# A change to a kernel

A Trainium2 kernel in raw Bass. Each change is traced through the code before it is run; then its result is given, and at the end why.

## The inputs

From the reference program:

~~~python
D_MODEL = 1024
BATCH = 1
SEQ = 128
DEPTH = 2
DEC_BATCH = 1
DEC_SEQ = 512
PAST_LEN = 128
GRID_W = 64
HEAD_DIM = 64
A_HEADS = 6
A_KV = 2
A_GRP = A_HEADS // A_KV
C_HEADS = 6
C_KV = 2
C_GRP = C_HEADS // C_KV
B_GROUPS = 4
B_GROUP_CH = 64
B_WIDTH = B_GROUPS * B_GROUP_CH
A_Q = A_HEADS * HEAD_DIM
A_KVW = A_KV * HEAD_DIM
C_Q = C_HEADS * HEAD_DIM
C_KVW = C_KV * HEAD_DIM
N_BRANCH = 3
WINDOW = 128
BLOCK = 128
CHUNK = 128
N_EXPERTS = 16
EXPERT_FF = 1024
CAP_FACTOR = 2
ROPE_THETA = 10000.0
ROPE_FREQS = HEAD_DIM // 4
EPS = 1e-6
SPLIT_SIZES = (A_Q, A_KVW, A_KVW, B_WIDTH, B_WIDTH, C_Q, C_KVW, C_KVW, N_BRANCH * D_MODEL)
SPLIT_IDX = tuple(int(i) for i in np.cumsum(SPLIT_SIZES)[:-1])
IN_WIDTH = sum(SPLIT_SIZES)
kernel_name = 'hybrid_diffusion_prefix_step'
_drawn_inputs = setup_inputs
def setup_inputs(seed: int = 0) -> dict:
    key = jax.random.key(seed)
    ks = iter(jax.random.split(key, 40))
    def nrm(shape, scale=1.0):
        return jax.random.normal(next(ks), shape, jnp.float32) * scale
    def gain(shape):
        return 1.0 + nrm(shape, 0.02)
    D, E, F = D_MODEL, N_EXPERTS, EXPERT_FF
    return {
        'x_prompt': nrm((BATCH, SEQ, D)),
        'x_sample': nrm((DEC_BATCH, DEC_SEQ, D)),
        'cache_a_k': nrm((DEC_BATCH, DEPTH, PAST_LEN, A_KV, HEAD_DIM)),
        'cache_a_v': nrm((DEC_BATCH, DEPTH, PAST_LEN, A_KV, HEAD_DIM)),
        'cache_c_k': nrm((DEC_BATCH, DEPTH, PAST_LEN, C_KV, HEAD_DIM)),
        'cache_c_v': nrm((DEC_BATCH, DEPTH, PAST_LEN, C_KV, HEAD_DIM)),
        'c': nrm((DEC_BATCH, D)),
        'c_ctx': nrm((D,)),
        'norm1_g': gain((DEPTH, D)),
        'w_mod': nrm((DEPTH, D, 6 * D), 0.5 * D ** -0.5),
        'b_mod': nrm((DEPTH, 6 * D), 0.01),
        'w_in': nrm((DEPTH, D, IN_WIDTH), D ** -0.5),
        'a_q_norm': gain((DEPTH, HEAD_DIM)),
        'a_k_norm': gain((DEPTH, HEAD_DIM)),
        'a_sink': nrm((DEPTH, A_HEADS), 0.5),
        'b_v_norm': gain((DEPTH, B_WIDTH)),
        'b_ws': nrm((DEPTH, B_GROUPS, CHUNK, CHUNK), CHUNK ** -0.5),
        'b_bs': gain((DEPTH, B_GROUPS, CHUNK)),
        'c_q_norm': gain((DEPTH, HEAD_DIM)),
        'c_k_norm': gain((DEPTH, HEAD_DIM)),
        'w_a_o': nrm((DEPTH, A_Q, D), A_Q ** -0.5),
        'w_b_o': nrm((DEPTH, B_WIDTH, D), B_WIDTH ** -0.5),
        'w_c_o': nrm((DEPTH, C_Q, D), C_Q ** -0.5),
        'w_out': nrm((DEPTH, D, D), D ** -0.5),
        'norm2_g': gain((DEPTH, D)),
        'w_router': nrm((DEPTH, D, E), D ** -0.5),
        'b_router': nrm((DEPTH, E), 0.01),
        'w_gate': nrm((DEPTH, E, D, F), D ** -0.5),
        'w_up': nrm((DEPTH, E, D, F), D ** -0.5),
        'w_down': nrm((DEPTH, E, F, D), F ** -0.5),
    }
def setup_inputs(seed=0):
    import zlib
    import numpy as np
    out = dict(_drawn_inputs(seed))
    spreads = {}
    factors = {'cache_a_k': 5.161,
     'cache_a_v': 4.39,
     'cache_c_k': 7.808,
     'cache_c_v': 7.114,
     'norm1_g': 2.931,
     'b_mod': 3.751,
     'a_q_norm': 8.0,
     'a_k_norm': 2.729,
     'a_sink': 8.0,
     'b_v_norm': 8.0,
     'b_bs': 8.0,
     'c_q_norm': 8.0,
     'c_k_norm': 2.906,
     'norm2_g': 6.106,
     'b_router': 8.0}
    for name, (base, spread) in spreads.items():
        noise = np.random.default_rng([zlib.crc32(name.encode()), seed]).standard_normal(out[name].shape)
        drawn = base * np.exp(spread * noise) if base else spread * noise
        out[name] = jnp.asarray(drawn.astype(out[name].dtype))
    for name, factor in factors.items():
        out[name] = (out[name] * factor).astype(out[name].dtype)
    return out
~~~

## The kernel

This version passes the check below. Parts that the changes do not touch are left out, as marked.

~~~python
from contextlib import ExitStack
import concourse.bass as bass
from concourse import mybir
D = 1024
KB = D // 128
NS = 4
NT = NS + 1
N = 128 * NT
DEPTH = 2
HD = 64
E = 16
CS, CP = 64, 16
CT = CS + CP
UB = 4
UNITS_E = 12 * E
AHEAD = 3
ERING = 5
FFC = 6
EPS = 1e-6
SCALE = HD ** -0.5
PARTS = [("gate", 0), ("up", 0)] + [p for e in range(E - 1) for p in (("gate", e + 1), ("down", e), ("up", e + 1))] + \
    [("down", E - 1)]
PART_NO = {p: i for i, p in enumerate(PARTS)}
TURNS_E = [("x", 0)] + [t for p in PARTS for t in ({"gate": [("x", 1)] if p[1] == 0 else [("h", p[1] - 1)],
                                                   "down": [("x", p[1] + 2)] if p[1] + 2 < E else [],
                                                   "up": []}[p[0]])] + [("h", E - 1)]
TURN_E = {t: i for i, t in enumerate(TURNS_E)}
TE = len(TURNS_E)
TURN_AT = {PART_NO[("gate", 0)]: ("x", 1)}
TURN_AT |= {PART_NO[("gate", e + 1)]: ("h", e) for e in range(E - 1)}
TURN_AT |= {PART_NO[("down", e)]: ("x", e + 2) for e in range(E - 2)}
QU, GV, WO = 7, 12, 4
WU = QU + GV + WO
NK = (2, 3, 3)
MC, MR = 8, 16
MODS = MC + MR
UNITS = 16
def unit(u):
    p, kv = divmod(u, 2)
    bi, item = divmod(p, 4)
    return 1 - bi, kv, item, 3 if item == 3 else 4, [4] if item == 3 else [0, 1, 2, 3, 5]
def span(u, b):
    br, kv, item, nt, blocks = unit(u)
    if item == 3 or br == 1 or b == 5:
        return 0, nt
    return max(b - 1, 0), min(b + 2, NS)
def score_steps(u):
    br, kv, item, nt, blocks = unit(u)
    return 1 if item == 3 else (5 if br else 4)
def weave(main, fill):
    out, k = [], 0
    for i, m in enumerate(main):
        out.append(m)
        while k < len(fill) and (k + 1) * len(main) <= (i + 1) * len(fill):
            out += fill[k]
            k += 1
    return out + [t for f in fill[k:] for t in f]
def attention(units):
    def first(u):
        return [("qt", u)] + [("s", u, i) for i in range(score_steps(u))]
    def second(u):
        blocks = unit(u)[4]
        out = []
        for i in range(len(blocks) + 1):
            if i < len(blocks):
                out.append(("st", u, blocks[i]))
            if i:
                out.append(("pv", u, blocks[i - 1]))
        return out
    out, late = first(units[0]) + [("mt", units[0])], []
    for i, u in enumerate(units):
        more = i + 1 < len(units)
        nxt = first(units[i + 1]) if more else []
        own = second(u)
        k = max(len(own) - 3, 1)
        out += weave(own[:k], [[t] for t in late + nxt]) + own[k:-1]
        if more:
            out.append(("mt", units[i + 1]))
        out += [own[-1], ("nm", u)]
        late = [("nt", u // 2)] if u % 2 else []
    return out + late
def steps(l):
    mods = [(l, j) for j in range(MC, MODS)] + ([(l + 1, j) for j in range(MC)] if l + 1 < DEPTH else [])
    pending = []
    def mod():
        if pending:
            return [("ms", *pending.pop())]
        if mods:
            pending.append(mods.pop(0))
            return [("mp", *pending[0])]
        return []
    def part(wu, *parts):
        return [("w", wu, i) for i in parts] if wu < WU else []
    s = []
    if l:
        s += part(0, 0, 1, 2, 3) + part(1, 0, 1, 2, 3)
    s += [("x", 0), ("x", 1), ("x", 2)]
    if l == 0:
        s += [("cond",), ("sq", 0), ("sq", 1)]
        for j in range(MC):
            s.append(("mp", l, j))
            if j:
                s.append(("ms", l, j - 1))
        s += [("ms", l, MC - 1)] + part(0, 0, 1, 2, 3)
    else:
        for i in range(8):
            s += mod()
        s += [("sq", 0), ("sq", 1)]
    s.append(("ht", 0))
    for t in range(NT):
        if t + 3 < NT:
            s.append(("x", t + 3))
        if t + 2 < NT:
            s.append(("sq", t + 2))
        if t + 1 < NT:
            s.append(("ht", t + 1))
        s.append(("q", 0, t))
        if l == 0 and t:
            s += part(1, t - 1)
    s.append(("tab",))
    for t in range(NT):
        s.append(("q", 1, t))
        s.append(("ns", 1, t))
        if t in (1, 3):
            s += mod()
        if t:
            s += part(2, t - 1)
    s += [("nr", 1), ("ws",)]
    for u in (2, 3):
        for t in range(NT):
            s.append(("q", u, t))
            if t < 4:
                s += mod()
            if t:
                s += part(u + 1, t - 1)
            if u == 2:
                s.append(("na", 1, t))
            if u == 3 and t in (1, 3):
                s.append(("kt", 1, t // 2))
# ... lines 140 to 219 left out
STEPS = [steps(l) for l in range(DEPTH)]
ALL = [(l, *s) for l in range(DEPTH) for s in STEPS[l]]
def number(kinds):
    return {k: i for i, k in enumerate(k for k in ALL if k[1] in kinds)}
FG = number(("mp", "ms", "q", "g", "p", "o"))
def emptied_by_act(k):
    return k[1] in ("mp", "g") or k[1] == "q" and k[3] % 2 == 0
FA = {k: i for i, k in enumerate(k for k in FG if emptied_by_act(k))}
FD = {k: i for i, k in enumerate(k for k in FG if not emptied_by_act(k))}
FG_AT = list(FG)
TN = number(("ws", "kt", "qt", "mt", "nt", "sv", "ob"))
TN_AT = list(TN)
TA = {k: i for i, k in enumerate(k for k in TN if k[1] != "sv")}
TD = {k: i for i, k in enumerate(k for k in TN if k[1] in ("kt", "qt", "nt", "sv", "ob"))}
SN = number(("s",))
STN = number(("st",))
PVN = number(("pv",))
MO = number(("mp",))
MS_ROW = {k: i for i, k in enumerate(k for k in ALL if k[1] == "ms" and k[3] >= MC)}
GN = number(("g",))
PN = number(("p",))
MDN = number(("md",))
NSN = number(("ns",))
ON = number(("o",))
WN = number(("w",))
RN = number(("sq", "nr", "bn", "x1"))
def w_last(l, wu):
    if wu < QU:
        return FG[l, "q", wu, NT - 1]
    if wu < QU + GV:
        return FG[l, "g", wu - QU, 1, 1]
    return FG[l, "o", wu - QU - GV, NT - 1]
def w_slot(l, wu):
    return 2 if wu == WU - 1 else (l * (WU - 1) + wu) % 2
def w_before(l, wu):
    if wu == WU - 1:
        return FG[l, "p", GV - 1, 1, 1]
    if wu >= 2:
        return w_last(l, wu - 2)
    return w_last(l - 1, WU - 3 + wu) if l else None
def q_cols(u):
    return [("c", 0), ("c", 256), ("b", 256), ("b", 0), ("v", 0), ("a", 0), ("a", 256)][u]
EARLY = 5
def early(k):
    return k[0] == 0 and k[1] == "mp" and k[2] == 0 and k[3] < MC
MSLOT = [k for k in MO if not early(k)]
MSN = {k: i for i, k in enumerate(MSLOT)}
E_SLOT_N = [len(range(s, E * FFC, ERING)) for s in range(ERING)]
def w_part(k):
    return k[1] == "w" and k[3] == 0
def released(k):
    l, kind = k[:2]
    first = FG[0, "mp", 0, MC - 1 - EARLY] if l == 0 else -1
    if kind == "w":
        b = w_before(l, k[2])
        return first if b is None or l and k[2] < 2 else b
    if kind == "mp":
        if early(k):
            return FG[0, "mp", 0, k[3] - EARLY] if k[3] >= EARLY else -1
        return FG[MSLOT[MSN[k] - 1]] if MSN[k] else first
    if kind == "wo":
        return FG[l, "p", k[2] - 2, 1, 1] if k[2] >= 2 else first
    return FG[l, "q", 0, NT - 1]
LOADS = [sorted([k for k in ALL if k[0] == l and (k[1] in ("mp", "wo") or w_part(k))] + [(l, "vgain")], key=released)
         for l in range(DEPTH)]
def build(nc, A, outs, scratch):
    f32 = mybir.dt.float32
    f32r = mybir.dt.float32r
    u32 = mybir.dt.uint32
    ALU = mybir.AluOpType
    ACT = mybir.ActivationFunctionType
    AX = mybir.AxisListType
    y_prompt, y_sample, new_a_k, new_a_v, new_c_k, new_c_v = outs
    xs_d, xn_d, g_d, graw_d = scratch
    ctx = ExitStack()
    with ctx:
        def sem(name):
            return ctx.enter_context(nc.semaphore(name))
        end = [(nc.sbuf_base + 31) // 32 * 32]
        def place(name, at, shape, dt=f32):
            t = nc.alloc_sbuf_tensor_at(name, shape, dt, offset=int(at))
            return t
        def small(name, shape, dt=f32):
            n = 4
            for d in shape[1:]:
                n *= d
            at = end[0]
            end[0] += (n + 31) // 32 * 32
            return place(name, at, shape, dt)
        ident = small("ident", [128, 128])
        identr = small("identr", [128, 128], f32r)
        maskr = small("maskr", [128, 2, 128], f32r)
        ckraw = small("ckraw", [128, 2, 128])
        condP = small("condP", [128, KB, 32])
        sel = small("sel", [128, 2])
# ... lines 315 to 341 left out
        K = 1024
# ... lines 343 to 361 left out
        WR = [place(f"WR{i}", w_at[i], [128, KB, 256]) for i in range(3)]
        WL = [place(f"WL{i}", w_at[i], [128, KB, 256], f32r) for i in range(3)]
        WH = [place(f"WH{i}", (z_hi, z_hi + 8 * K, z_yc + 8 * K)[i], [128, KB, 256], f32r) for i in range(3)]
        MW = place("MW", z_ring + 16 * K, [128, KB, 256])
        MWE = place("MWE", z_ht, [128, EARLY, KB, 256])
        WOR = place("WOR", z_wo, [128, 2, 3, 256])
        WOL = place("WOL", z_wo, [128, 2, 3, 256], f32r)
        WOH = place("WOH", z_wo + 6 * K, [128, 2, 3, 256], f32r)
        HTH = place("HTH", z_ht, [128, KB, N], f32r)
        HTL = place("HTL", z_ht + 20 * K, [128, KB, N], f32r)
        MG = place("MG", z_mg, [128, KB, N])
        YB = place("YB", z_mg, [128, NT, 512])
        TB = place("TB", z_mg + 10 * K, [128, 2, 4, NT, HD])
        SQA = place("SQA", z_mg, [128, 2, 512])
        TMA = place("TMA", z_gs + 2560, [128, 512])
        YC = place("YC", z_yc, [128, NT, 512])
        YA = place("YA", z_ya, [128, NT, 512])
        OBH = place("OBH", z_ob, [128, 2, N], f32r)
        OBL = place("OBL", z_ob + 5 * K, [128, 2, N], f32r)
        OCH = place("OCH", z_oc, [128, 3, N], f32r)
        OCL = place("OCL", z_oc + 7680, [128, 3, N], f32r)
        OAH = place("OAH", z_yc, [128, 3, N], f32r)
        OAL = place("OAL", z_yc + 7680, [128, 3, N], f32r)
        VS = place("VS", z_vs, [128, 2, NT + 1, 2, HD + 1])
# ... lines 386 to 389 left out
        P = place("P", z_p, [128, 3, 512])
        NP = place("NP", z_np, [128, NS, 128])
        MX = place("MX", z_mt, [128, 2, NS, 66], f32r)
        GS = place("GS", z_gs, [128, 2, 320])
        GT = place("GT", z_gs + 2560, [128, 320])
        XS = [place(f"XS{i}", z_oc + 4 * K * i, [128, D]) for i in range(3)]
        XN = [place(f"XN{i}", z_oc + 12 * K + 4 * K * i, [128, D]) for i in range(2)]
        HM = [place(f"HM{i}", (z_oc + 20 * K, z_qs)[i], [128, D]) for i in range(2)]
        SQC = place("SQC", z_p, [128, 2, 512])
        TMC = place("TMC", z_p + 4 * K, [128, 512])
        JUNK = place("JUNK", z_p, [128, D])
        ROPE = place("ROPE", z_ks, [128, 2, NT, HD])
        GAIN = place("GAIN", z_ks + 2560, [128, 4, HD])
        WSR = place("WSR", z_ks + 4 * K, [128, 4, 128])
        WST = place("WST", z_oc + 8 * K, [128, 4, 128])
        VGAIN = place("VGAIN", z_oc + 10 * K, [128, 256])
        SQB = place("SQB", z_oc + 3 * K, [128, NT * 256])
# ... lines 407 to 409 left out
        MTH = place("MTH", z_oc, [128, KB, N], f32r)
        MTL = place("MTL", z_oc + 20 * K, [128, KB, N], f32r)
# ... lines 412 to 415 left out
        XM = [place(f"XM{i}", z_ht + 20 * K + 4 * K * i, [128, D]) for i in range(2)]
        JUNK2 = place("JUNK2", z_ht + 28 * K, [128, D])
        G1 = place("G1", z_ht + 32 * K, [128, 2, D])
        UPD = place("UPD", z_wo, [128, 2, 256])
        M2 = place("M2", z_mg, [128, 2, 2, D])
        z_r = z_yc + 12 * K
        aff = place("aff", z_r, [128, NT, E])
        slots = place("slots", z_r + 512, [E, 2, CT])
        topv = place("topv", z_r + 1536, [48, CS])
        rmax = place("rmax", z_r + 1792, [128, NT])
        rsum = place("rsum", z_r + 1856, [128, NT])
        rrec = place("rrec", z_r + 1920, [128, NT])
        affT = place("affT", z_r + 2 * K, [48, 512])
        affT2 = place("affT2", z_r + 4 * K, [48, 512])
        e_at = [z_mg + 16 * K, z_ring, z_ring + 16 * K, z_ring + 32 * K, z_mg]
        ER = [place(f"ER{i}", e_at[i], [128, 4, D]) for i in range(ERING)]
        z_m = z_ring + 48 * K
        w_hi = place("w_hi", z_oc, [128, UB, 2, D], f32r)
        w_lo = place("w_lo", z_oc + 32 * K, [128, UB, 2, D], f32r)
        xT = place("xT", z_m, [128, 2, 2, KB, CT], f32r)
        hT = place("hT", z_m + 10 * K, [128, 2, KB, CT], f32r)
        xg = place("xg", z_m + 15 * K, [CT, 2, D])
        hh = place("hh", z_m + 23 * K, [CT, D])
        sil = place("sil", z_m + 27 * K, [CT, D])
        osc = place("osc", z_m + 31 * K, [CT, 2, D])
        g2bc = place("g2bc", z_m + 39 * K, [CT, D])
        assert z_m + 43 * K <= z_mg and z_oc + 64 * K <= z_end + 2048
        ps = ctx.enter_context(nc.psum_tensor("ps", [128, 8, 512], f32))
        w_in = [sem(f"w_in{i}") for i in range(3)]
        m_in = sem("m_in")
        early_in = [sem(f"early_in{i}") for i in range(EARLY)]
        wo_in = [sem(f"wo_in{i}") for i in range(2)]
        e_in = [sem(f"e_in{i}") for i in range(ERING)]
        x_in = [sem(f"x_in{i}") for i in range(3)]
        cond_in = sem("cond_in")
        col_in = sem("col_in")
        par_in = sem("par_in")
        PARS = 11
        const_ready = sem("const_ready")
        cond_silu = sem("cond_silu")
        cond_done = sem("cond_done")
        cond_ready = sem("cond_ready")
        fg_done = sem("fg_done")
        f_act = sem("f_act")
        f_dve = sem("f_dve")
        t_done = sem("t_done")
        t_act = sem("t_act")
        t_dve = sem("t_dve")
        row_saved = sem("row_saved")
        mod_ready = sem("mod_ready")
        sq_done = sem("sq_done")
        xn_ready = sem("xn_ready")
        hq_done = sem("hq_done")
        hq_free = [sem(f"hq_free{i}") for i in range(2)]
        ht_hi = sem("ht_hi")
        ht_lo = sem("ht_lo")
        w_high = sem("w_high")
        w_low = sem("w_low")
        wo_high = sem("wo_high")
        wo_low = sem("wo_low")
        nsq_done = sem("nsq_done")
        nred = sem("nred")
        rs_ready = sem("rs_ready")
        st4_ready = sem("st4_ready")
        y_ready = sem("y_ready")
        ws_ready = sem("ws_ready")
        gelu_done = sem("gelu_done")
        v_ready = sem("v_ready")
        s_done = sem("s_done")
        s_red = sem("s_red")
        mx_ready = sem("mx_ready")
# ... lines 487 to 528 left out
        ADDED = [0, 16 * E, 16 * E + 32 * E]
        def rows_in(l, t):
            if l:
                return xs_d[128 * t:128 * t + 128]
            return A["x_sample"][0, 128 * t:128 * t + 128] if t < NS else A["x_prompt"][0]
        def rows_out(l, t):
            if l < DEPTH - 1:
                return xs_d[128 * t:128 * t + 128]
            return y_sample[0, 128 * t:128 * t + 128] if t < NS else y_prompt[0]
        def w_filled(eng, l, wu):
            n = l + 1 if wu == WU - 1 else (l * (WU - 1) + wu) // 2 + 1
            eng.wait_ge(w_in[w_slot(l, wu)], 16 * n)
        def w_free(eng, l, wu):
            b = w_before(l, wu)
            if b is not None:
                eng.wait_ge(fg_done, b + 1)
        def raw_of(n):
            m = n // 2
            return m % ERING, m // ERING, ER[m % ERING][:, 2 * (n % 2):2 * (n % 2) + 2]
        def pair(v):
            return ("B", "C", "A")[v // 4]
        def turned_out(tok, low):
            if tok[0] == "ob":
                o, i = (OBH, OBL)[low], tok[1]
                if i < 2:
                    return o[:, i, 0:512], ps[:, 5]
                return o[:, 0:2, 512:640], ps[:, 5, 0:256].rearrange("p (g n) -> p g n", g=2)
            bi, item = divmod(tok[1], 4)
            o = ((OCH, OCL), (OAH, OAL))[bi][low]
            if item < 3:
                return o[:, item, 0:512], ps[:, 5]
            return o[:, 0:3, 512:640], ps[:, 5, 0:384].rearrange("p (g n) -> p g n", g=3)
        block = ctx.enter_context(nc.Block())
        @block.sync
        def _(sp):
            sp.dma_start(condrow[0:KB], A["c"][0].rearrange("(k p) -> k p", p=128)).then_inc(cond_in, 16)
            sp.dma_start(condrow[KB:2 * KB], A["c_ctx"].rearrange("(k p) -> k p", p=128)).then_inc(cond_in, 16)
            for l in range(DEPTH):
                def load(k):
                    if k[1] == "mp":
                        _, _, lm, j = k
                        src = A["w_mod"][lm, j].rearrange("p (k n) -> p k n", k=KB)
                        if early(k):
                            if j >= EARLY:
                                sp.wait_ge(fg_done, FG[0, "mp", 0, j - EARLY] + 1)
                            sp.dma_start(MWE[:, j % EARLY], src).then_inc(early_in[j % EARLY], 16)
                        else:
                            n = MSN[k]
                            if n:
                                sp.wait_ge(fg_done, FG[MSLOT[n - 1]] + 1)
                            sp.dma_start(MW[:, :, :], src).then_inc(m_in, 16)
                    elif k[1] == "w":
                        wu = k[2]
                        w_free(sp, l, wu)
                        if l and wu < 2:
                            sp.wait_ge(lo_ready, l * UNITS_E)
                        sp.dma_start(WR[w_slot(l, wu)][:, :, :],
                                     A["w_in_out"][l, wu].rearrange("p (k n) -> p k n", k=KB)
                                     ).then_inc(w_in[w_slot(l, wu)], 16)
                    elif k[1] == "vgain":
                        sp.wait_ge(hq_done, l * 4 * NT + 2 * NT)
                        par(VGAIN[:, :], A["b_v_norm"][l:l + 1].to_broadcast([128, 256]))
                    else:
                        v = k[2]
                        nk = NK[v // 4]
                        if v >= 2:
                            sp.wait_ge(fg_done, FG[l, "p", v - 2, 1, 1] + 1)
                        elif l:
                            sp.wait_ge(added, ADDED[l])
                        sp.dma_start(WOR[:, v % 2, 0:nk], A[f"w_o_{pair(v).lower()}"][l, v % 4].rearrange(
                            "p (k n) -> p k n", k=nk)).then_inc(wo_in[v % 2], 16)
                def par(dst, src):
                    sp.dma_start(dst, src).then_inc(par_in, 16)
                ahead = 2 if l else 0
                for k in LOADS[l][:ahead]:
                    load(k)
                if l:
                    sp.wait_ge(added, ADDED[l])
                if l == 0:
                    for k in LOADS[l][:EARLY]:
                        load(k)
                    ahead = EARLY
                    for d in range(DEPTH):
                        sp.dma_start(bcol[:, d], A["b_col"][d]).then_inc(col_in, 16)
                        sp.dma_start(ncol[:, d], A["n_col"][d]).then_inc(col_in, 16)
                par(ROPE[:, :, :, :], A["rope"])
                par(GAIN.rearrange("p a d -> p (a d)"), A["qk_gain"][l:l + 1].to_broadcast([128, 4 * HD]))
                par(WSR[:, :, :], A["b_ws"][l].rearrange("g p q -> p g q"))
                par(sink[:, :], A["a_sink"][l:l + 1].to_broadcast([128, 6]))
                par(brt[:, :], A["b_router"][l:l + 1].to_broadcast([128, E]))
                par(bs[:, :], A["b_bs"][l])
                par(ckraw[:, :, :], A["cache_k"][l])
                par(wr[:, :, :], A["w_router"][l].rearrange("(k p) n -> p k n", p=128))
                for br in range(2):
                    par(VS[:, br, NT, :, 0:HD], A["cache_v"][l, :, br].rearrange("p (v d) -> p v d", v=2))
                for k in LOADS[l][ahead:]:
                    load(k)
                for m in range(E * FFC):
                    if m == 0:
                        sp.wait_ge(fg_done, w_last(l, WU - 1) + 1)
                        sp.wait_ge(md_lo, (l + 1) * KB)
                    if m == 3:
                        sp.wait_ge(x_ready, (l + 1) * WO * NT)
                    if m == 4:
                        sp.wait_ge(xm_ready, (l + 1) * NT)
                    if m >= ERING:
                        sp.wait_ge(lo_ready, l * UNITS_E + 2 * (m - ERING) + 2)
                    p, e = PARTS[m // 2]
                    w = A[f"w_{p}"]
                    sp.dma_start(ER[m % ERING][:, :, :], w[l, e, m % 2].rearrange("p (k n) -> p k n", k=4)
                                 ).then_inc(e_in[m % ERING], 16)
        @block.gpsimd
        def _(pool):
# ... lines 642 to 650 left out
            for l in range(DEPTH):
                for tok in STEPS[l]:
                    kind = tok[0]
                    key = (l, *tok)
                    if kind == "ms" and tok[2] >= MC:
                        pool.wait_ge(f_dve, FD[key] + 1)
                        c = 256 * (tok[2] - MC)
                        pool.dma_start(graw_d[:, c:c + 256], rowb[:, :]).then_inc(row_saved, 16)
                    elif kind == "kv":
# ... lines 660 to 686 left out
                    elif kind == "g1":
                        pool.wait_ge(g_saved, 32 * (l + 1))
                        pool.wait_ge(fg_done, FG[l, "g", GV - 1, 1, 1] + 1)
                        for s in range(2):
                            pool.dma_start(G1[:, s], g_d[s, 0:1].to_broadcast([128, D])).then_inc(g1_in, 16)
                        pool.wait_ge(md_lo, KB * (l + 1))
                        for a in range(2):
                            for s in range(2):
                                pool.dma_start(M2[:, a, s], g_d[s, 1 + a:2 + a].to_broadcast([128, D])
                                               ).then_inc(m2_in, 16)
                    elif kind == "h2":
# ... lines 698 to 705 left out
                pool.sem_inc(moe_init, 1)
                pool.dma_start(g2bc[0:CS], g_d[0, 3:4, :].to_broadcast([CS, D])).then_inc(g2_in, 16)
                pool.dma_start(g2bc[CS:CT], g_d[1, 3:4, :].to_broadcast([CP, D])).then_inc(g2_in, 16)
                for n in range(AHEAD):
                    pool.wait_ge(hi_ready, l * UNITS_E + n + 1)
# ... lines 711 to 713 left out
                def gather(e):
                    if e >= 2:
                        pool.wait_ge(te_done, l * 2 * TE + 2 * TURN_E["x", e - 2] + 2)
                    pool.indirect_dma_start(xg[:, e % 2], None, xn_d,
                                            bass.IndirectOffsetOnAxis(ap=idxs[:, e:e + 1], axis=0)
                                            ).then_inc(xg_ready[e % 2], 16)
                def add(e):
                    pool.wait_ge(out_ready, l * E + e + 1)
                    pool.wait_ge(added, ADDED[l] + 16 * (1 + l // (DEPTH - 1)) * e)
                    o = osc[:, e % 2]
                    if l < DEPTH - 1:
                        pool.indirect_dma_start(xs_d, bass.IndirectOffsetOnAxis(ap=idxs[:, e:e + 1], axis=0), o, None,
                                                compute_op=ALU.add).then_inc(added, 16)
                    else:
                        pool.indirect_dma_start(y_sample[0], bass.IndirectOffsetOnAxis(ap=idxs[0:CS, e:e + 1], axis=0),
                                                o[0:CS], None, compute_op=ALU.add).then_inc(added, 16)
                        pool.indirect_dma_start(y_prompt[0], bass.IndirectOffsetOnAxis(ap=idxp[:, e:e + 1], axis=0),
                                                o[CS:CT], None, compute_op=ALU.add).then_inc(added, 16)
# ... lines 732 to 740 left out
        def _(pe):
# ... lines 742 to 745 left out
            def bank_of(key):
                n = FG[key]
                if n >= 2:
                    b = FG_AT[n - 2]
                    if b in FA:
                        pe.wait_ge(f_act, FA[b] + 1)
                    else:
                        pe.wait_ge(f_dve, FD[b] + 1)
                return 6 + n % 2
            def t_bank(key):
                n = TN[key]
                if n:
                    b = TN_AT[n - 1]
                    if b in TD:
                        pe.wait_ge(t_dve, TD[b] + 1)
                    else:
                        pe.wait_ge(t_act, TA[b] + 1)
            def turned(srcs):
                for i, s in enumerate(srcs):
                    last = nc.tensor.transpose(ps[:, 5, 128 * i:128 * i + 128], s, ident[:, :])
                last.then_inc(t_done, 1)
            def h_turn(n, src):
                for h in range(2):
                    pe.wait_ge(hq_free[h], n)
                    for k in range(4):
                        last = nc.tensor.transpose(ps[:, 2 + h, 128 * k:128 * k + 128],
                                                   src[:, 512 * h + 128 * k:512 * h + 128 * k + 128], ident[:, :])
                    last.then_inc(hq_done, 1)
            for l in range(DEPTH):
                for tok in STEPS[l]:
                    kind = tok[0]
                    key = (l, *tok)
                    if kind == "mp":
                        _, lm, j = tok
                        if early(key):
# ... lines 781 to 791 left out
                    elif kind == "ms":
                        _, lm, j = tok
                        pe.wait_ge(f_act, FA[l, "mp", lm, j] + 1)
                        bank = bank_of(key)
                        src = part[:, MO[l, "mp", lm, j] % 2]
                        if j < MC:
                            for c in range(2):
                                last = nc.tensor.matmul(ps[:, bank, 2 * c:2 * c + 2], src[:, 128 * c:128 * c + 128],
# ... lines 800 to 833 left out
                    elif kind == "p":
                        _, v, s, h = tok
                        if s == 0 and h == 0:
                            pe.wait_ge(wo_low, l * GV + v + 1)
                        br = pair(v)
                        if v % 4 == 0 and s == 0 and h == 0:
                            of = {"B": ("ob", 2), "C": ("nt", 3), "A": ("nt", 7)}[br]
                            pe.wait_ge(t_dve, TD[l, *of] + 1)
                        oh, ol = {"B": (OBH, OBL), "C": (OCH, OCL), "A": (OAH, OAL)}[br]
                        bank = bank_of(key)
                        nk = NK[v // 4]
                        for k in range(nk):
                            for i, (a, b) in enumerate(((WOH, oh), (WOL, oh), (WOH, ol))):
                                last = nc.tensor.matmul(ps[:, bank, 0:320], a[:, v % 2, k, 128 * s:128 * s + 128],
                                                        b[:, k, 320 * h:320 * h + 320],
                                                        start=k == 0 and i == 0, stop=k == nk - 1 and i == 2)
                        last.then_inc(fg_done, 1)
                    elif kind == "o":
                        _, w0, t = tok
                        if w0 == 0 and t == 0:
                            pe.wait_ge(md_lo, (l + 1) * KB)
                        wu = QU + GV + w0
                        bank = bank_of(key)
                        w = w_slot(l, wu)
                        c = slice(128 * t, 128 * t + 128)
                        for k in range(KB):
                            if t == 0 and k % 2 == 0:
                                pe.wait_ge(w_low, WN[l, "w", wu, k // 2] + 1)
                            for i, (a, b) in enumerate(((MTH, WH), (MTH, WL), (MTL, WH))):
                                last = nc.tensor.matmul(ps[:, bank, 0:256], a[:, k, c], b[w][:, k],
                                                        start=k == 0 and i == 0, stop=k == KB - 1 and i == 2)
                        last.then_inc(fg_done, 1)
                    elif kind == "ws":
                        pe.wait_ge(par_in, 16 * (l * PARS + PARS - 1))
                        t_bank(key)
                        turned([WSR[:, g] for g in range(4)])
                    elif kind == "kt":
                        _, br, i = tok
                        y = (YA, YC)[br]
                        if i == 0:
                            pe.wait_ge(y_ready, (2 * l + (2 - br)) * NT)
                        t_bank(key)
                        rows = [y[:, t, 384:512] for t in range(NT)] + [ckraw[:, br]]
                        turned(rows[0:4] if i == 0 else rows[4:6])
                    elif kind == "qt":
                        br, kv, item, nt, blocks = unit(tok[1])
                        y = (YA, YC)[br]
                        t_bank(key)
                        pairs = [(t, item) for t in range(nt)] if item < 3 else [(NS, g) for g in range(3)]
                        turned([y[:, t, 128 * g:128 * g + 128] for t, g in pairs])
                    elif kind == "sv":
                        t_bank(key)
                        if tok[1] == 0:
                            pe.wait_ge(v_ready, l + 1)
                        for i, t in enumerate(range(2 * tok[1], min(2 * tok[1] + 2, NT))):
                            for g in range(4):
                                last = nc.tensor.matmul(ps[:, 5, 256 * i + 64 * g:256 * i + 64 * g + 64], WST[:, g],
                                                        YB[:, t, 256 + 64 * g:320 + 64 * g], start=True, stop=True)
                        last.then_inc(t_done, 1)
                    elif kind == "ob":
                        t_bank(key)
                        if tok[1] == 0:
                            pe.wait_ge(t_dve, TD[l, "sv", 2] + 1)
                        i = tok[1]
                        turned([YB[:, t, 128 * i:128 * i + 128] for t in range(4)] if i < 2 else
                               [YB[:, NS, 128 * c:128 * c + 128] for c in range(2)])
                    elif kind == "s":
# ... lines 901 to 1066 left out
        def _(act):
            copy = lambda out, src, **kw: nc.scalar.activation(out, src, ACT.Copy, **kw)
            def root(out, src):
                nc.scalar.activation(out, src, ACT.Sqrt, bias=eps[:, :]).then_inc(rs_ready, 1)
# ... lines 1071 to 1074 left out
            for l in range(DEPTH):
                for tok in STEPS[l]:
# ... lines 1077 to 1085 left out
                    elif kind == "sq":
# ... lines 1087 to 1091 left out
                        root(rs5[:, t:t + 1], st5[:, t:t + 1])
                    elif kind == "mp":
                        _, lm, j = tok
                        n = MO[key]
# ... lines 1096 to 1256 left out
                def hi(n):
                    slot, load, raw = raw_of(n)
                    act.wait_ge(e_in[slot], 16 * (l * E_SLOT_N[slot] + load + 1))
                    if n >= UB:
                        act.wait_ge(unit_used, l * UNITS_E + n - UB + 1)
                    copy(w_hi[:, n % UB], raw).then_inc(hi_ready, 1)
                def turned_hi(kind, e):
                    i = TURN_E[kind, e]
                    dst = xT[:, e % 2] if kind == "x" else hT
                    for h in range(2):
                        act.wait_ge(te_done, l * 2 * TE + 2 * i + h + 1)
                        copy(dst[:, 0, 4 * h:4 * h + 4], ps[:, 6 + h, 0:4 * CT].rearrange("p (k n) -> p k n", k=4)
                             ).then_inc(te_hi, 1)
# ... lines 1270 to 1289 left out
        def _(dve):
            steps_ = [0]
            TT, TS, STT = nc.vector.tensor_tensor, nc.vector.tensor_scalar, nc.vector.scalar_tensor_tensor
            def mark(ins):
                steps_[0] += 1
                ins.then_inc(dve_step, 1)
            def done(behind=0):
                dve.wait_ge(dve_step, steps_[0] - behind)
            def link(ins):
                mark(ins)
                done()
# ... lines 1301 to 1310 left out
            for l in range(DEPTH):
                for tok in STEPS[l]:
# ... lines 1313 to 1318 left out
                        if t >= 2:
                            dve.wait_ge(hq_done, l * 4 * NT + 2 * (t - 1))
                        TS(XN[t % 2][:, :], XS[t % 3][:, :], rs5[:, t:t + 1], None, ALU.mult).then_inc(xn_ready, 1)
                    elif kind == "ms":
                        _, lm, j = tok
                        dve.wait_ge(fg_done, FG[key] + 1)
                        bank = 6 + FG[key] % 2
                        if j < MC:
                            dve.wait_ge(col_in, 64)
                            a, k = divmod(2 * j, KB)
                            TT(modcol[:, lm, a, k:k + 2], ps[:, bank, 0:4].rearrange("p (k s) -> p k s", s=2),
                               bcol[:, lm, 2 * j:2 * j + 2, None].to_broadcast([128, 2, 2]), ALU.add
                               ).then_inc(f_dve, 1)
                        else:
                            dve.wait_ge(row_saved, 16 * MS_ROW[key])
                            nc.vector.tensor_copy(rowb[:, :], ps[0:2, bank, 0:256]).then_inc(f_dve, 1)
                        if (lm, j) == (l + 1, MC - 1) or (lm, j) == (0, MC - 1):
                            dve.wait_ge(f_dve, FD[key] + 1)
                            STT(modcol[:, lm, 1], modcol[:, lm, 1], 1.0, ncol[:, lm, :, None].to_broadcast([128, KB, 2]),
                                ALU.add, ALU.mult).then_inc(mod_ready, 1)
                    elif kind == "w":
                        _, wu, i = tok
                        s = w_slot(l, wu)
                        c = slice(2 * i, 2 * i + 2)
                        dve.wait_ge(w_high, WN[key] + 1)
                        TT(WL[s][:, c], WR[s][:, c], WH[s][:, c].bitcast(f32), ALU.subtract).then_inc(w_low, 1)
                    elif kind == "wo":
                        v = tok[1]
                        nk = NK[v // 4]
                        dve.wait_ge(wo_high, l * GV + v + 1)
                        TT(WOL[:, v % 2, 0:nk], WOR[:, v % 2, 0:nk], WOH[:, v % 2, 0:nk].bitcast(f32), ALU.subtract
                           ).then_inc(wo_low, 1)
                    elif kind == "tab":
                        dve.wait_ge(par_in, 16 * (l * PARS + PARS - 1))
                        link(TS(sink8[:, :], sink[:, :], 1.0 / SCALE, None, ALU.mult))
                        for a in range(4):
                            TT(TB[:, 0, a], ROPE[:, 0], GAIN[:, a:a + 1].to_broadcast([128, NT, HD]), ALU.mult)
                            s5 = ROPE[:, 1].rearrange("p t (a b c) -> p t a b c", a=2, b=2)
                            o5 = TB[:, 1, a].rearrange("p t (a b c) -> p t a b c", a=2, b=2)
                            g4 = GAIN[:, a].rearrange("p (a b c) -> p a b c", a=2, b=2)
                            for b in range(2):
                                TT(o5[:, :, :, b], s5[:, :, :, b],
                                   g4[:, None, :, 1 - b].to_broadcast([128, NT, 2, 16]), ALU.mult)
                        TS(MX[:, :, :, :].rearrange("p a t n -> p (a t n)"), ROPE[:, :, :, :].rearrange(
                            "p a t n -> p (a t n)")[:, 0:2 * NS * 66], 0.0, None, ALU.mult)
                        link(nc.vector.memset(VS[:, :, :, :, HD:HD + 1], 1.0))
                    elif kind == "ht":
                        t = tok[1]
                        s = 0 if t < NS else 1
                        if t == 0:
                            dve.wait_ge(mod_ready, l + 1)
                        dve.wait_ge(hq_done, l * 4 * NT + 2 * t + 2)
                        if t >= 2:
                            dve.wait_ge(ht_lo, l * NT + t - 1)
                        for k in range(4):
                            last = TS(HM[t % 2][:, 512 + 128 * k:640 + 128 * k], ps[:, 3, 128 * k:128 * k + 128],
                                      modcol[:, l, 1, 4 + k, s:s + 1], modcol[:, l, 0, 4 + k, s:s + 1],
                                      ALU.mult, ALU.add)
                        last.then_inc(hq_free[1], 1)
                        dve.wait_ge(ht_hi, l * NT + t + 1)
                        c = slice(128 * t, 128 * t + 128)
                        TT(HTL[:, :, c], HM[t % 2][:, :].rearrange("p (k n) -> p k n", k=KB),
                           HTH[:, :, c].bitcast(f32), ALU.subtract).then_inc(ht_lo, 1)
                    elif kind == "q":
                        if key in FD:
                            _, u, t = tok
                            dve.wait_ge(fg_done, FG[key] + 1)
# ... lines 1386 to 1393 left out
                    elif kind == "ns":
                        _, br, t = tok
                        dve.wait_ge(nsq_done, NSN[key] + 1)
                        nc.vector.tensor_reduce(st8[:, 8 * t:8 * t + 8], (SQA, SQC)[br][:, t % 2].rearrange("p (h d) -> p h d", h=8),
                                                axis=AX.X, op=ALU.add).then_inc(nred, 1)
                    elif kind == "nr":
                        dve.wait_ge(rs_ready, RN[key] + 1)
                        link(nc.vector.reciprocal(rs8[:, :], rs8[:, :]))
                    elif kind == "na":
                        _, br, t = tok
                        y = (YA, YC)[br][:, t]
                        tm = (TMA, TMC)[br]
                        if t == 0:
                            dve.wait_ge(f_act, FA[l, "q", (6, 1)[br], 4] + 1)
                        yh = y.rearrange("p (h d) -> p h d", h=8)
                        link(TT(yh, yh, rs8[:, 8 * t:8 * t + 8, None].to_broadcast([128, 8, HD]), ALU.mult))
                        y5 = y.rearrange("p (h a b c) -> p h a b c", h=8, a=2, b=2)
                        t5 = tm[:, :].rearrange("p (h a b c) -> p h a b c", h=8, a=2, b=2)
                        for i, (h0, n) in enumerate(((0, 6), (6, 2))):
                            s4 = TB[:, 1, 2 * br + i, t].rearrange("p (a b c) -> p a b c", a=2, b=2)
                            for b in range(2):
                                mark(TT(t5[:, h0:h0 + n, :, b], y5[:, h0:h0 + n, :, 1 - b],
                                        s4[:, None, :, b].to_broadcast([128, n, 2, 16]), ALU.mult))
                        done()
                        for i, (h0, n) in enumerate(((0, 6), (6, 2))):
                            mark(TT(yh[:, h0:h0 + n], yh[:, h0:h0 + n],
                                    TB[:, 0, 2 * br + i, t:t + 1].to_broadcast([128, n, HD]), ALU.mult))
                        done()
                        TT(y, y, tm[:, :], ALU.add).then_inc(y_ready, 1)
                    elif kind == "bn":
                        dve.wait_ge(gelu_done, 2 * l + 2)
                        nc.vector.tensor_reduce(st4[:, :], SQB[:, :].rearrange("p (h d) -> p h d", h=4 * NT),
                                                axis=AX.X, op=ALU.add).then_inc(st4_ready, 1)
                        dve.wait_ge(par_in, 16 * (l * PARS + PARS))
                        v = YB[:, :, 256:512]
                        link(TT(v, v, VGAIN[:, None, :].to_broadcast([128, NT, 256]), ALU.mult))
                        dve.wait_ge(rs_ready, RN[key] + 1)
                        link(nc.vector.reciprocal(rs4[:, :], rs4[:, :]))
                        for t in range(NT):
                            vt = YB[:, t, 256:512].rearrange("p (g c) -> p g c", g=4)
                            last = TT(vt, vt, rs4[:, 4 * t:4 * t + 4, None].to_broadcast([128, 4, HD]), ALU.mult)
                        last.then_inc(v_ready, 1)
                    elif kind == "sv":
                        dve.wait_ge(t_done, TN[key] + 1)
                        if tok[1] == 0:
                            dve.wait_ge(v_ready, l + 1)
                        for i, t in enumerate(range(2 * tok[1], min(2 * tok[1] + 2, NT))):
                            for g in range(4):
                                u = YB[:, t, 64 * g:64 * g + 64]
                                last = STT(u, ps[:, 5, 256 * i + 64 * g:256 * i + 64 * g + 64], bs[:, g:g + 1], u,
                                           ALU.add, ALU.mult)
                        last.then_inc(t_dve, 1)
                    elif kind == "kt":
                        _, br, i = tok
                        dve.wait_ge(t_act, TA[key] + 1)
                        c = slice(0, 512) if i == 0 else slice(512, 768)
                        n = c.stop - c.start
                        if br == 1 and i == 0:
                            link(nc.vector.memset(ones[64:65, :], 1.0))
                            for v in range(2):
                                for j in range(3):
                                    nc.vector.tensor_copy(KS2[64:65, v, 256 * j:256 * j + 256], ones[64:65, :])
                        nc.vector.tensor_copy(KS2[0:64, :, c], KS1[0:64, :, c].bitcast(f32))
                        TT(KS1[64:128, 0, c], ps[0:64, 5, 0:n], KS1[0:64, 0, c].bitcast(f32), ALU.subtract)
                        TT(KS1[64:128, 1, c], ps[64:128, 5, 0:n], KS1[64:128, 1, c].bitcast(f32),
                           ALU.subtract).then_inc(t_dve, 1)
                    elif kind == "qt":
# ... lines 1461 to 1498 left out
                    elif kind == "nm":
# ... lines 1500 to 1512 left out
                        TT(NP[:, 0:nt, HD * kv:HD * kv + HD], o[:, :, 0:HD],
                           rden[:, 0:nt, None].to_broadcast([128, nt, HD]), ALU.mult).then_inc(n_ready, 1)
                    elif kind in ("nt", "ob"):
                        dve.wait_ge(t_act, TA[key] + 1)
# ... lines 1517 to 1572 left out
                dve.wait_ge(rt_done, l + 1)
                bc = lambda a: a[:, :, None].to_broadcast([128, NT, E])
                link(TT(aff[:, :, :], ps[:, 4, 0:NT * E].rearrange("p (t e) -> p t e", t=NT),
                        brt[:, None, :].to_broadcast([128, NT, E]), ALU.add))
                link(nc.vector.tensor_reduce(rmax[:, :], aff[:, :, :], axis=AX.X, op=ALU.max))
                TT(aff[:, :, :], aff[:, :, :], bc(rmax), ALU.subtract).then_inc(lg_ready, 1)
# ... lines 1579 to 1606 left out
                def lo(n):
                    dve.wait_ge(hi_ready, l * UNITS_E + n + 1)
                    TT(w_lo[:, n % UB], raw_of(n)[2], w_hi[:, n % UB].bitcast(f32), ALU.subtract).then_inc(lo_ready, 1)
                def turned_lo(kind, e):
                    i = TURN_E[kind, e]
                    dst = xT[:, e % 2] if kind == "x" else hT
                    for h in range(2):
                        dve.wait_ge(te_hi, l * 2 * TE + 2 * i + h + 1)
                        TT(dst[:, 1, 4 * h:4 * h + 4], ps[:, 6 + h, 0:4 * CT].rearrange("p (k n) -> p k n", k=4),
                           dst[:, 0, 4 * h:4 * h + 4].bitcast(f32), ALU.subtract).then_inc(te_free, 1)
# ... lines 1617 to 1648 left out
def kernel(**inputs):
# ... lines 1650 to 1653 left out
    def units(w, rows=KB):
        n = w.shape[2] // 256
        return w.reshape(DEPTH, rows, 128, n, 256).transpose(0, 3, 2, 1, 4).reshape(DEPTH, n, 128, rows * 256)
# ... lines 1657 to 1691 left out
    for k, v in a.items():
        arrays[f"in_{k}"] = np.ascontiguousarray(v)
        aps[k] = nc.dram_tensor(f"in_{k}", v.shape, f32, kind="ExternalInput").ap()
    shapes = [(1, 128, D), (1, 512, D)] + [(1, DEPTH, 128, 2, HD)] * 4
    outs = [nc.dram_tensor(f"out_{i}", s, f32, kind="ExternalOutput").ap() for i, s in enumerate(shapes)]
    scratch = [nc.dram_tensor(n, s, f32, kind="Internal").ap()
# ... lines 1698 to 1702 left out
~~~

## The check

Each version is built for the chip and then run in the instruction-level simulator with its race detector on. The run must end, and the outputs must be finite and agree with the reference within bounds. A version can fail by a data race, a semaphore race, a deadlock, NaN or inf, wrong values, a read of memory that it has not written, or a refusal by the build. The simulator fills memory that was never written with NaN and refuses most reads of bytes that still belong to an earlier tile.

## Change 1, to the kernel above

~~~diff
--- before.py
+++ after.py
@@ -103,7 +103,7 @@
                 s.append(("ms", l, j - 1))
         s += [("ms", l, MC - 1)] + part(0, 0, 1, 2, 3)
     else:
-        for i in range(8):
+        for i in range(3):
             s += mod()
         s += [("sq", 0), ("sq", 1)]
     s.append(("ht", 0))
@@ -278,7 +278,7 @@
             return FG[0, "mp", 0, k[3] - EARLY] if k[3] >= EARLY else -1
         return FG[MSLOT[MSN[k] - 1]] if MSN[k] else first
     if kind == "wo":
-        return FG[l, "p", k[2] - 2, 1, 1] if k[2] >= 2 else first
+        return FG[l, "p", k[2] - 2, 1, 1] if k[2] >= 2 else FG[l, "mp", l, MC + 1] if l else first
     return FG[l, "q", 0, NT - 1]
 LOADS = [sorted([k for k in ALL if k[0] == l and (k[1] in ("mp", "wo") or w_part(k))] + [(l, "vgain")], key=released)
          for l in range(DEPTH)]
@@ -599,7 +599,7 @@
                             "p (k n) -> p k n", k=nk)).then_inc(wo_in[v % 2], 16)
                 def par(dst, src):
                     sp.dma_start(dst, src).then_inc(par_in, 16)
-                ahead = 2 if l else 0
+                ahead = 4 if l else 0
                 for k in LOADS[l][:ahead]:
                     load(k)
                 if l:
~~~

### Trace

1. The hunks.
- Hunk 1: for `l` = 1, the opening `mod()` calls in `steps` drop from 8 to 3. This touches the order of "mp"/"ms" steps, `FG`, `FA`, `FD`, `MSN`, banks 6/7, `MW`, `m_in`, `row_saved`.
- Hunk 2: the sort key of "wo" loads v = 0, 1 in layer 1 goes from -1 to `FG[1, "mp", 1, MC + 1]`. This touches the order of `LOADS[1]`, `WOR`, `wo_in`.
- Hunk 3: SP issues 4 loads, not 2, before `sp.wait_ge(added, ADDED[l])`. This touches `WR`, `MW`, `added`.

2. Keys in `LOADS[1]`. `first` = -1 for l = 1. "w" 0 and 1 return `first`. The "mp" j = 8 of layer 1 returns `FG[MSLOT[MSN-1]]`, a layer-0 step, (0, "mp", 1, 7) if all mods are issued in order. j = 9 returns `FG[1,"mp",1,8]`; j = 10 returns `FG[1,"mp",1,9]`, the new "wo" key.
Before: w0, w1, wo0, wo1, mp8, and so on. After: w0, w1, mp8, mp9, then the ties, which a stable sort leaves in `ALL` order: mp10, wo0, wo1. So `LOADS[1][:4]` = w0, w1, mp8, mp9.

3. What guards mp8? Only `sp.wait_ge(fg_done, FG[MSLOT[n - 1]] + 1)`, met in layer 0, plus whatever SP waited on earlier. Before the change it came after `added >= 256`, the end of all expert work. Now it follows w0/w1, which run `sp.wait_ge(lo_ready, l * UNITS_E)`, that is `lo_ready >= 192`.

4. Does `MW` overlap live expert buffers? `MW` is at `z_ring + 16 K`, size 8·256·4 = 8 KiB, so it covers ring bytes 16–24 K. `e_at[2] = z_ring + 16 * K`, so ER[2] covers 16–32 K and `MW` is its first half. ER[2] receives m = 2, 7, …, 92 (units 184, 185 last).
The visible readers are ACT's `hi(n)` and DVE's `lo(n)`. `lo(n)` starts with `dve.wait_ge(hi_ready, l * UNITS_E + n + 1)` and then increments `lo_ready`. 192 equals E·FFC·2 = 16·6·2, all units of layer 0. At 192, every `lo` has completed, and `hi_ready` reached 192 before the last one. The ER DMA writes precede `hi` through `e_in`. ER[2] is free when mp8 is issued.

5. Other tenants of those bytes. `z_m = z_ring + 48 K` lies above, so `xT`, `hT`, `xg`, `osc` are clear. `w_hi`/`w_lo` span `z_oc` to `z_oc + 64 K`; the assert `z_m + 43 * K <= z_mg` and `z_oc + 64 * K <= z_end + 2048` point to a separate zone. The zone definitions are left out. PE's last read of `MW` in layer 0 is covered by the `fg_done` wait of step 3.

6. Can mp9 block SP before `added`? It waits for `fg_done >= FG[1,"mp",1,8] + 1`. The new order of layer 1 is w parts, x0–x2, mp8, ms8, mp9, sq0, sq1, ht0. PE reaches mp8 after its layer-0 expert work. It needs `m_in` (mp8 is already issued), `bank_of` on two layer-0 groups, and `condP`.
All 96 expert loads were issued before this point, so the expert phase needs nothing more from SP. The printed DVE "w" step waits on `w_high`, fed by w0/w1, already issued. PE's "mp" body and the x loads are left out; no printed line makes mp8 depend on anything SP issues later. After the wait, `MW` is released by PE's mp8 completion.

7. The parameter loads. `par(...)` still follows `sp.wait_ge(added, ADDED[l])`, and it precedes mp10. `par_in` counting is unchanged: 10 loads, then vgain, `PARS` = 11.

8. Later SP order against PE. mp10 waits for PE's mp9, which precedes ht0. wo0 and wo1 wait for `added`, already met, so `WOR` is still written after the expert phase. Next come w2 and vgain, keyed `FG[1,"q",0,4]`; vgain waits for `hq_done >= 30`, reached after ht4.
PE continues with ms9 at ("q",1,1) and mp10 at ("q",1,3). mp11, keyed on mp10, follows w2 and vgain, and PE needs it only in u = 2. w3 is keyed on q(1,4), later than mp10. Every wait matches its key, so SP blocks in PE's order without a cycle.

9. A pending mp9 across ("q",0,·). Its "ms" reads `part[:, MO % 2]` after `f_act`. The next mp is issued only after `pending` is popped, so the two slots are not overrun. Bank release follows `FG_AT[n - 2]`, recomputed from the new order.

10. Are all mods issued? Layer 1 has 16 mods, so 32 calls. Layer 0 has 24 mods, so 48 calls, with no opening loop. Layer 1 needs 29 calls beyond the opening 3, from code that serves 48 in layer 0. The consumers ("gates", the rest of `steps`) are left out. In layer 1 each mod advances by 3 calls against layer 0's positions, so it comes no later than there.

11. Weighing. No printed line gives a race or a cycle. The riskiest new access is the early DMA into `MW` over ER[2], closed by `sp.wait_ge(lo_ready, l * UNITS_E)` in the w0 load. Residual risk lies in the unseen zone layout and PE's "mp" waits. The version is expected to pass.

Verdict before the run: it passes the check (chance of passing: 80 in 100).

### Result

The version failed with a semaphore race.

~~~text
SemaphoreRace: SP (I-540) increments semaphore 121:par_in from 336 to 352 and is not ordered after DVE (I-22072)'s wait for it >= 336, which can be met by SP (I-521) (incremented it to 192), SP (I-522) (incremented it to 208), SP (I-523) (incremented it to 224), SP (I-524) (incremented it to 240), SP (I-525) (incremented it to 256), SP (I-526) (incremented it to 272), SP (I-527) (incremented it to 288), SP (I-528) (incremented it to 304), SP (I-529) (incremented it to 320), SP (I-530) (incremented it to 336) and also by SP (I-522) (incremented it to 208), SP (I-523) (incremented it to 224), SP (I-524) (incremented it to 240), SP (I-525) (incremented it to 256), SP (I-526) (incremented it to 272), SP (I-527) (incremented it to 288), SP (I-528) (incremented it to 304), SP (I-529) (incremented it to 320), SP (I-530) (incremented it to 336) and this update: on hardware the wait may pass afte
~~~

## Trying a fix

The message (cut after "pass afte") concerns layer 1. Ten `par` loads, I-521 to I-530, raise `par_in` from 176 to 336; I-540 is the `VGAIN` load, 336 to 352. DVE's wait is `16 * (l * PARS + PARS - 1)` = 16·21 = 336, most likely that of "tab". I-540 waits only for `hq_done` and, through w2, for `fg_done` of q(0,4); neither follows DVE's wait. Before, mp8 to mp11 were loaded after the parameters and used before q(0,4), which likely ordered the ten completions before `VGAIN`. With `ahead = 4` and three opening `mod()` calls, mp8 and mp9 precede them and mp10 is used at q(1,3). So `VGAIN`'s 16 can replace I-521's. A repair can order `VGAIN` after the ten increments. A wait on SP before it does so for DVE and for PE's equal wait in "ws".

~~~diff
--- before.py
+++ after.py
@@ -588,4 +588,5 @@
                     elif k[1] == "vgain":
                         sp.wait_ge(hq_done, l * 4 * NT + 2 * NT)
+                        sp.wait_ge(par_in, 16 * (l * PARS + PARS - 1))
                         par(VGAIN[:, :], A["b_v_norm"][l:l + 1].to_broadcast([128, 256]))
                     else:
~~~

SP now sees 160 in layer 0 and 336 in layer 1 before it issues `VGAIN`, so the eleventh increment follows all ten that DVE and PE count. The ten loads are issued earlier by SP and need nothing later, so no cycle arises. No count or space changes. The remaining risk is a second fault behind this one: another left-out consumer that leaned on the old load order, or the early `MW` writes over `ER[2]`. Chance of passing: 82 in 100.

The patched version passed the check.

The run confirms that the wait on `par_in` before the `VGAIN` load closes the race and that change 1 otherwise passes; the patched version was not run on a chip. It cures the fault and keeps all three hunks. It gives up the overlap of `VGAIN`, and of the loads SP issues behind it, with the parameter loads. That the old `MW` loads had been the protection leans on left-out lines of PE, and no run tested it alone.

## Why change 1 failed

When DMAs in flight share a semaphore, a wait for at least a count is sound only if each increment that it did not count is ordered after the wait or after the increments that it counted. The Trainium skill, "DMA: Bandwidth & Descriptors", gives the hardware side: when DMAs in flight share a semaphore, a later one's early engine completions can fill the count. The same page says that an engine's increment lands after its earlier writes. A 128-partition `MW` load behind the `par` loads, once consumed, therefore covered them. A chip could be harmed: "tab" could read `ROPE` or `GAIN` early if one engine lags.

The trace in hindsight. Step 7 stopped short: "`par_in` counting is unchanged: 10 loads, then vgain, `PARS` = 11." The totals are right, but it checked only them and assumed that the eleventh increment could not mix with the first ten. The printed `PARS - 1` in "tab" and "ws" is a partial count, sound only if `VGAIN` is ordered after the ten have landed or after the wait.

Step 8 held the evidence. It listed what SP issues between `par` and vgain (mp10, wo0, wo1, w2) with each wait, but did not test them for the order of the `par_in` increments. mp10 waits on PE's mp9, whose load now precedes `par`; the "wo" loads wait on `added`; w2 waits on ("q", 0, 4); vgain waits on `hq_done >= 30`. The steps waited on come before "tab" in `steps`, and the `added` count is that of layer 0's expert phase. That order fits the nine instructions between I-530 and I-540: five waits and four loads.

Step 11's "No printed line gives a race" is therefore false. Step 6 also miscounts, without harm: the printed `bank_of` makes mp8 wait on one earlier group, `FG_AT[n - 2]`, not on two. Step 8's "Every wait matches its key" is also false, without harm: wo0 and wo1 are keyed on mp9 but wait on `added`, and vgain is keyed on ("q", 0, 4) but waits on `hq_done`.

To carry over. When a change moves DMA loads on a queue, or the steps that consume them, find every wait below the full count of a shared DMA semaphore (here `PARS - 1`). Check that each DMA whose increment such a wait does not count is still ordered after that wait, or after the landing of the DMAs that it counts.
